# A change to a kernel

A Trainium2 kernel in Tile for eight cores. Each change is traced through the code before it is run; then its result is given, and at the end why.

## The inputs

From the reference program:

~~~python
D_MODEL = 1024
BATCH = 1
SEQ = 512
DEPTH = 2
N_MIXERS = 2
HEAD_DIM = 64
N_HEADS = D_MODEL // HEAD_DIM
FOX_HEADS = N_HEADS
DSA_Q_HEADS = N_HEADS
DSA_KV_HEADS = 4
GROUP = DSA_Q_HEADS // DSA_KV_HEADS
IDX_HEADS = 8
IDX_DIM = 64
TOPK_MAX = 256
Q_BLOCK = 128
D_FF = 2816
CONV_WIDTH = 3
EPS = 1e-6
FORGET_BIAS = 3.0
N_FOX_LAYERS = (DEPTH + 1) // 2
N_DSA_LAYERS = DEPTH // 2
FOX_IN = 3 * FOX_HEADS * HEAD_DIM + FOX_HEADS
DSA_QW = DSA_Q_HEADS * HEAD_DIM
DSA_KVW = DSA_KV_HEADS * HEAD_DIM
DSA_SPLITS = [DSA_QW, DSA_QW + DSA_KVW, DSA_QW + 2 * DSA_KVW,
              DSA_QW + 2 * DSA_KVW + IDX_HEADS * IDX_DIM,
              DSA_QW + 2 * DSA_KVW + IDX_HEADS * IDX_DIM + IDX_DIM]
DSA_IN = DSA_SPLITS[-1] + IDX_HEADS
kernel_name = 'hybrid_fox_dsa_convffn'
_drawn_inputs = setup_float32
def setup_float32(seed: int = 0) -> dict:
    key = jax.random.key(0)
    ks = jax.random.split(key, 24)
    f32 = jnp.float32
    def dense(k, shape, fan_in, mult=1.0):
        return jax.random.normal(k, shape, f32) * (mult * fan_in ** -0.5)
    def gain(k, shape):
        return 1.0 + 0.02 * jax.random.normal(k, shape, f32)
    return {
        'x': jax.random.normal(ks[0], (BATCH, SEQ, D_MODEL), f32),
        'c': jax.random.normal(ks[1], (BATCH, D_MODEL), f32),
        'w_ada': dense(ks[2], (DEPTH, D_MODEL, 6 * D_MODEL), D_MODEL, 0.5),
        'b_ada': 0.01 * jax.random.normal(ks[3], (DEPTH, 6 * D_MODEL), f32),
        'g_norm_mix': gain(ks[4], (DEPTH, D_MODEL)),
        'g_norm_ffn': gain(ks[5], (DEPTH, D_MODEL)),
        'fox_w_in': dense(ks[6], (N_FOX_LAYERS, D_MODEL, FOX_IN), D_MODEL),
        'fox_b_f': FORGET_BIAS + 0.1 * jax.random.normal(ks[7], (N_FOX_LAYERS, FOX_HEADS), f32),
        'fox_g_q': gain(ks[8], (N_FOX_LAYERS, HEAD_DIM)),
        'fox_g_k': gain(ks[9], (N_FOX_LAYERS, HEAD_DIM)),
        'fox_w_out': dense(ks[10], (N_FOX_LAYERS, FOX_HEADS * HEAD_DIM, D_MODEL), FOX_HEADS * HEAD_DIM),
        'dsa_w_in': dense(ks[11], (N_DSA_LAYERS, D_MODEL, DSA_IN), D_MODEL),
        'dsa_g_q': gain(ks[12], (N_DSA_LAYERS, HEAD_DIM)),
        'dsa_g_k': gain(ks[13], (N_DSA_LAYERS, HEAD_DIM)),
        'dsa_g_kidx': gain(ks[14], (N_DSA_LAYERS, IDX_DIM)),
        'dsa_w_out': dense(ks[15], (N_DSA_LAYERS, DSA_QW, D_MODEL), DSA_QW),
        'ffn_w_up': dense(ks[16], (DEPTH, D_MODEL, 2 * D_FF), D_MODEL),
        'ffn_conv_w': dense(ks[17], (DEPTH, CONV_WIDTH, D_FF), CONV_WIDTH),
        'ffn_conv_b': 0.01 * jax.random.normal(ks[18], (DEPTH, D_FF), f32),
        'ffn_w_down': dense(ks[19], (DEPTH, D_FF, D_MODEL), D_FF),
    }
def setup_float32(seed=0):
    import zlib
    import numpy as np
    out = dict(_drawn_inputs(seed))
    spreads = {}
    factors = {'g_norm_ffn': 3.821,
     'fox_b_f': 28.328,
     'fox_g_q': 7.79,
     'fox_g_k': 6.145,
     'dsa_g_q': 33.493,
     'dsa_g_k': 31.774,
     'dsa_g_kidx': 10.534,
     'ffn_conv_b': 5.371}
    for name, (base, spread) in spreads.items():
        noise = np.random.default_rng([zlib.crc32(name.encode()), seed]).standard_normal(out[name].shape)
        drawn = base * np.exp(spread * noise) if base else spread * noise
        out[name] = __import__('jax').numpy.asarray(drawn.astype(out[name].dtype))
    for name, factor in factors.items():
        out[name] = (out[name] * factor).astype(out[name].dtype)
    return out
def setup_inputs():
    return {k: jnp.asarray(v).astype(jnp.bfloat16) for k, v in setup_float32(0).items()}
~~~

## The kernel

This version passes the check below. Parts that the changes do not touch are left out, as marked.

~~~python
import numpy as np
import ml_dtypes
import concourse.bass as bass
from concourse import mybir
from concourse.kernels.custom_comms.mesh import tile_mesh_allgather_device, tile_mesh_alltoall_device
G = [list(range(8))]
ALL8 = ("core_a", "core_b", "hbm")
BF = mybir.dt.bfloat16
FH = mybir.dt.float16
F32 = mybir.dt.float32
ACT = mybir.ActivationFunctionType
ALU = mybir.AluOpType
AX = mybir.AxisListType
NEG = -1.0e30
def input_shard_spec():
    return {
        "c": (None, ALL8),
        "w_ada": (None, ALL8, None),
        "fox_b_f": (None, ALL8),
        "ffn_conv_w": (None, None, ALL8),
        "ffn_conv_b": (None, ALL8),
        "ffn_w_down": (None, ALL8, None),
    }
def _split3(v):
    v = np.asarray(v, np.float32)
    out = []
    for _ in range(3):
        p = v.astype(ml_dtypes.bfloat16)
        out.append(p)
        v = (v - p.astype(np.float32)).astype(np.float32)
    return out
def _constants():
    r = np.arange(128)
    ident = (r[:, None] == r[None, :]).astype(np.float32)
    blk = ((r[:, None] // 64) == (r[None, :] // 64)).astype(np.float32)
    stack2 = ((r[:, None] % 64) == np.arange(64)[None, :]).astype(np.float32)
    fh = np.concatenate([ident, np.ones((128, 128)), blk, stack2], 1).astype(np.float16)
    triu = (r[:, None] <= r[None, :]).astype(np.float32)
    causal = np.where(r[None, :] > r[:, None], NEG, 0.0)
    idst = ((r[:, None] % 64) == (r[None, :] % 64)).astype(np.float32)
    k = np.arange(512)
    khi, klo = (k // 2 * 2).astype(np.float32), (k % 2).astype(np.float32)
    krow = np.zeros((128, 512), np.float32)
    krow[0:3] = khi
    krow[3:6] = klo
    slopes = np.exp2(-8.0 * np.arange(1, 17, dtype=np.float32) / 16).astype(np.float32)
    arow = np.zeros((128, 8 * 128), np.float32)
    for j in range(2):
        for b in range(2):
            for pr in range(2):
                t = (j * 2 + b) * 2 + pr
                for i in range(2):
                    head = 8 * j + 4 * b + 2 * pr + i
                    for n, p in enumerate(_split3(slopes[head])):
                        cols = slice(t * 128 + i * 64, t * 128 + i * 64 + 64)
                        arow[n, cols] = float(p)
                        arow[3 + n, cols] = float(p)
    bf = np.concatenate([ident, np.ones((128, 128)), triu, causal, idst, krow, arow], 1).astype(ml_dtypes.bfloat16)
    sela = np.zeros((128, 128), np.float32)
    selb = np.zeros((128, 128), np.float32)
    for m in range(128):
        sela[m % 64, m] = 1
        selb[64 + m % 64, m] = 1
    f32 = np.concatenate([sela, selb], 1).astype(np.float32)
    kk = np.arange(512)[None, :]
    qq = np.arange(512)[:, None]
    cm = np.where(kk > qq, np.float32(NEG), (-kk * np.float32(1e-30)).astype(np.float32)).astype(np.float32)
    return fh, bf, f32, cm
def kernel(tc, ins, outs):
    nc = tc.nc
    out = outs[0]
    V, S, T, PE = nc.vector, nc.scalar, nc.gpsimd, nc.tensor
    c_fh, c_bf, c_f32, c_cm = _constants()
    d_fh = nc.inline_tensor(c_fh, name="cst_fh")
    d_bf = nc.inline_tensor(np.ascontiguousarray(c_bf[:, 0:640]), name="cst_bf")
    d_ka = nc.inline_tensor(np.ascontiguousarray(c_bf[:, 640:2176]), name="cst_ka")
    d_f32 = nc.inline_tensor(c_f32, name="cst_f32")
    d_cm = nc.inline_tensor(c_cm, name="cst_cm")
    FM = ((0, 128), (128, 128), (256, 96))
    from contextlib import ExitStack
    with ExitStack() as es:
        es.enter_context(tc.manual_schedule(engines={mybir.EngineType.PE, mybir.EngineType.Activation, mybir.EngineType.DVE, mybir.EngineType.SP}))
        cp = es.enter_context(tc.sbuf_pool(name="cst", bufs=1))
        wk = es.enter_context(tc.sbuf_pool(name="wk", bufs=2))
        pa = es.enter_context(tc.psum_pool(name="pa", bufs=6))
        pb = es.enter_context(tc.psum_pool(name="pb", bufs=2))
        def T1(shape, dt, name, tag=None, bufs=None):
            if tag is None:
                return cp.tile(shape, dt, name=name)
            return cp.tile(shape, dt, name=name, tag=tag, bufs=bufs or 1)
        def EX(name, shape=(128, 8, 256), dt=FH):
            return T1(list(shape), dt, name, "ex", 4)
        def gather(out_, in_, stream, pattern="R p f -> S p R f"):
            tile_mesh_allgather_device(tc, out_, in_, pattern, replica_groups=G, stream=stream)
        def PA():
            return pa.tile([128, 512], F32, name="pa", tag="pa")
        def PB(dt=FH):
            return pb.tile([128, 1024], dt, name="pb", tag="pb")
        cc0 = T1([128, 1], BF, "cc0")
        S.dma_start(out=cc0[:], in_=ins["c"][:, :].rearrange("o p -> p o"))
        vr = T1([128, 128], BF, "vr")
        S.dma_start(out=vr[0:96, :], in_=ins["b_ada"][:, :].rearrange("l (g p) -> (l g) p", p=128))
        S.dma_start(out=vr[96:112, :], in_=ins["g_norm_mix"][:, :].rearrange("l (g p) -> (l g) p", p=128))
        S.dma_start(out=vr[112:128, :], in_=ins["g_norm_ffn"][:, :].rearrange("l (g p) -> (l g) p", p=128))
        S.preload_act_table_set("silu_and_others")
        wada = T1([128, 2, 6144], BF, "wada", "w24")
        nc.sync.dma_start(out=wada[:, 0, 0:2048], in_=ins["w_ada"][0, :, 0:2048])
        xin = ins["x"][0]
        xn2 = [T1([128, 2, 1024], BF, f"xn{n}", f"yp{n}") for n in range(2)]
        xn = [xn2[t // 2][:, t % 2, :] for t in range(4)]
        for t in range(4):
            nc.sync.dma_start(out=xn[t], in_=xin[t * 128:(t + 1) * 128, :])
            if t == 1:
                fh = T1([128, 448], FH, "fh")
                nc.sync.dma_start(out=fh[:], in_=d_fh[:, :])
        spid = nc.sync.partition_id()
        vpid = nc.vector.partition_id()
        wfox = T1([128, 8, 386], BF, "wfox", "w6")
        fsrc = ins["fox_w_in"][0].rearrange("(c p) n -> p c n", p=128)
        for n in range(3):
            nc.sync.dma_start(out=wfox[:, :, n * 128:(n + 1) * 128], in_=fsrc[:, :, bass.ds(spid * 128 + n * 1024, 128)])
            if n == 0:
                nc.sync.dma_start(out=wfox[:, :, 384:386], in_=fsrc[:, :, bass.ds(spid * 2 + 3072, 2)])
        bf = T1([128, 640], BF, "bf")
        nc.sync.dma_start(out=bf[:], in_=d_bf[:, :])
        bfv = T1([128, 2], BF, "bfv")
        nc.sync.dma_start(out=bfv[:], in_=ins["fox_b_f"][0:1, :].to_broadcast([128, 2]))
        gr = T1([5, 2, 64], BF, "gr")
        for n, k in enumerate(["fox_g_q", "fox_g_k", "dsa_g_q", "dsa_g_k", "dsa_g_kidx"]):
            nc.sync.dma_start(out=gr[n:n + 1, :, :], in_=ins[k][0:1, :].unsqueeze(1).to_broadcast([1, 2, 64]))
        cvr = T1([8, 352], BF, "cvr")
        nc.sync.dma_start(out=cvr[0:6, :], in_=ins["ffn_conv_w"][:, :, :].rearrange("l t f -> (l t) f"))
        nc.sync.dma_start(out=cvr[6:8, :], in_=ins["ffn_conv_b"][:, :])
        xo = T1([128, 4, 128], BF, "xo")
        wfo = T1([128, 8, 128], BF, "wfo", "wo")
# ... lines 136 to 138 left out
        ka = T1([128, 1536], BF, "ka")
        cmt = T1([128, 256], F32, "cmt")
        onef = T1([8, 128], F32, "onef")
        V.memset(onef[:], 1.0)
        epsc = T1([128, 2], F32, "epsc")
        V.memset(epsc[:, 0:1], 1e-6)
        V.memset(epsc[:, 1:2], 1.0)
        warm = T1([128, 512], BF, "warm")
        V.memset(warm[:], 0.0)
        sixteen = T1([128, 2, 128], FH, "sixteen")
        V.memset(sixteen[:], 0.0)
        for n in range(2):
            V.memset(sixteen[32 * n:32 * n + 2, n, :], 16.0)
        cpt = T1([128, 4, 128], FH, "cpt")
        V.memset(cpt[:], 0.0)
        mb = T1([128, 512], BF, "mb")
        T.memset(mb[:], 0.0)
        def gate(t, dep=None):
            if dep is None:
                V.memset(t, 0.0)
            else:
                V.tensor_copy(t, dep)
        def tables(name):
            S.preload_act_table_set(name)
        def load_rest_ada():
            gate(wada[0:1, 0, 2048:2049])
            for n in range(2):
                nc.sync.dma_start(out=wada[:, 0, 2048 + 2048 * n:4096 + 2048 * n], in_=ins["w_ada"][0, :, 2048 + 2048 * n:4096 + 2048 * n])
            nc.sync.dma_start(out=wfo[:], in_=ins["fox_w_out"][0].rearrange("(c p) n -> p c n", p=128)[:, :, bass.ds(spid * 128, 128)])
            nc.sync.dma_start(out=xo[:], in_=xin[:, bass.ds(spid * 128, 128)].rearrange("(t p) f -> p t f", p=128))
            for n in range(3):
                nc.sync.dma_start(out=wada[:, 1, 2048 * n:2048 + 2048 * n], in_=ins["w_ada"][1, :, 2048 * n:2048 + 2048 * n])
        def load_ffn(l):
            wup.append(wff[l][:, 0:5632].rearrange("p (c n) -> p c n", c=8))
            wdn.append(wff[l][:, 5632:8704].rearrange("p (j n) -> p j n", j=3))
            gate(wup[l][0:1, 0, 0:1])
            src = ins["ffn_w_up"][l].rearrange("(c p) n -> p c n", p=128)
            nc.sync.dma_start(out=wup[l][:, :, 0:352], in_=src[:, :, bass.ds(spid * 352, 352)])
            nc.sync.dma_start(out=wup[l][:, :, 352:704], in_=src[:, :, bass.ds(spid * 352 + 2816, 352)])
            nc.sync.dma_start(out=wdn[l][:, 0:2, :], in_=ins["ffn_w_down"][l, 0:256, :].rearrange("(j p) n -> p j n", p=128))
            nc.sync.dma_start(out=wdn[l][0:96, 2, :], in_=ins["ffn_w_down"][l, 256:352, :])
        dsrc = ins["dsa_w_in"][0].rearrange("(c p) n -> p c n", p=128)
        def load_dsa1(dep):
            gate(wds[0:1, 0, 1024:1025], dep)
            for n in range(2):
                nc.sync.dma_start(out=wds[:, 4 * n:4 * n + 4, 1024:2120], in_=dsrc[:, 4 * n:4 * n + 4, 1024:2120])
            for b in range(2):
                nc.sync.dma_start(out=cmt[64 * b:64 * b + 64, :], in_=d_cm[bass.ds(spid * 64, 64), b * 256:(b + 1) * 256])
        selw = []
        def load_dsa2(dep):
            gate(wds[0:1, 0, 0:1], dep)
            selw.extend([T1([128, 128], F32, "sela", "f32a"), T1([128, 128], F32, "selb", "f32b")])
            for n in range(2):
                nc.sync.dma_start(out=wds[:, 4 * n:4 * n + 4, 0:1024], in_=dsrc[:, 4 * n:4 * n + 4, 0:1024])
            nc.sync.dma_start(out=ka[:], in_=d_ka[:, :])
            nc.sync.dma_start(out=selw[0][:], in_=d_f32[:, 0:128])
            nc.sync.dma_start(out=selw[1][:], in_=d_f32[:, 128:256])
        wdo = T1([128, 8, 128], BF, "wdo", "wo")
        osrc = ins["dsa_w_out"][0].rearrange("(j b i d) n -> b d j i n", j=2, b=2, i=4, d=64)
        def load_late():
            wff.append(T1([128, 8 * 704 + 3072], BF, "wff1", "w24"))
            gate(wdo[0:1, 0, 0:1])
            for b in range(2):
                for j in range(2):
                    nc.sync.dma_start(out=wdo[64 * b:64 * b + 64, 4 * j:4 * j + 4, :], in_=osrc[b, :, j, :, bass.ds(spid * 128, 128)])
            load_ffn(1)
        idh, oneh, blkh, stk = fh[:, 0:128], fh[:, 128:256], fh[:, 256:384], fh[:, 384:448]
        idb, oneb, triu, caus, idst = (bf[:, n * 128:(n + 1) * 128] for n in range(5))
        krow, arow = ka[:, 0:512], ka[:, 512:1536]
        def mm(o, l, r, start=True, stop=True):
            return PE.matmul(o, lhsT=l, rhs=r, start=start, stop=stop)
        cs = T1([128, 1], F32, "cs")
        S.activation(out=cs[:], in_=cc0[:], func=ACT.Silu)
        tables("natural_log_exp_and_others")
        cc = T1([128, 2], FH, "cc")
        V.tensor_copy(cc[:, 0:1], cs[:])
        V.tensor_tensor(out=cc[:, 1:2], in0=cs[:], in1=cc[:, 0:1], op=ALU.subtract)
        mod = T1([128, 96], F32, "mod")
        vec = T1([128, 128], F32, "vec")
        def matvec_part(part, blocks, at):
            ps = PA()
            m = len(blocks)
            for i, g in enumerate(blocks):
                mm(ps[:, 2 * i:2 * i + 2], wada[:, g // 48, (g % 48) * 128:(g % 48 + 1) * 128], cc[:])
            V.tensor_reduce(out=part[:, at:at + m], in_=ps[:, 0:2 * m].rearrange("p (n t) -> p n t", t=2), op=ALU.add, axis=AX.X)
        def matvec_send(blocks, tag, part=None):
            n = len(blocks)
            if part is None:
                part = T1([128, n], F32, "modp" + tag)
                matvec_part(part, blocks, 0)
            allp = T1([128, 8, n], F32, "moda" + tag)
            gather(allp[:], part[:], "m")
            return blocks, allp, tag
        def matvec_take(h, eng=V):
            blocks, allp, tag = h
            n = len(blocks)
            s = T1([128, n], F32, "mods" + tag)
            V.tensor_reduce(out=s[:], in_=allp[:].rearrange("p r n -> p n r"), op=ALU.add, axis=AX.X)
            eng.tensor_tensor(out=mod[:, blocks[0]:blocks[0] + n], in0=s[:], in1=vec[:, blocks[0]:blocks[0] + n], op=ALU.add)
        mva = matvec_send(list(range(0, 16)), "a")
        def keep_clock(n, ps=None):
            if n == 0:
                return
            ps = ps if ps is not None else PA()
            for _ in range(n):
                mm(ps[:], warm[:, 0:128], warm[:])
        keep_clock(7)
        def rsqrt_small(o, i, scale, eps):
            S.activation(out=o, in_=i, func=ACT.Ln, scale=scale, bias=eps)
            S.activation(out=o, in_=o, func=ACT.Exp, scale=-0.5)
        ss = T1([128, 4], F32, "ss")
        ri0 = T1([128, 4], F32, "ri0")
        dg0 = T1([128, 4, 128], FH, "dg0", "at")
        for t in range(4):
            junk = wk.tile([128, 1024], BF, name="junk", tag="rs")
            if t % 2 == 0:
                S.activation(out=junk[:], in_=xn[t], func=ACT.Square, accum_out=ss[:, t:t + 1])
            else:
                V.tensor_tensor_reduce(out=junk[:], in0=xn[t], in1=xn[t], scale=1.0, scalar=0.0, op0=ALU.mult, op1=ALU.add, accum_out=ss[:, t:t + 1])
        rsqrt_small(ri0[:], ss[:], 1.0 / 1024, epsc[:, 0:1])
        pv = PA()
# ... lines 260 to 265 left out
        a0 = T1([128, 8], F32, "a0")
        V.scalar_tensor_tensor(out=a0[:], in0=mod[:, 8:16], scalar=1.0, in1=vec[:, 96:104], op0=ALU.add, op1=ALU.mult)
        for t in range(4):
            V.tensor_scalar(out=dg0[:, t, :], in0=idh, scalar1=ri0[:, t:t + 1], scalar2=None, op0=ALU.mult)
# ... lines 270 to 275 left out
        def fox_qk(c):
            mm(pq[:], wfox[:, c, 0:128], hT[:, c, :], c == 0, c == 7)
            mm(pk_[:], wfox[:, c, 128:256], hT[:, c, :], c == 0, c == 7)
            for t in range(4):
                mm(pf[:, 2 * t:2 * t + 2], hT[:, c, t * 128:(t + 1) * 128], wfox[:, c, 384:386], c + t == 0, c == 7 and t == 3)
        for c in range(8):
# ... lines 282 to 284 left out
            if c % 2 == 0:
                S.activation(out=hT[:, c, :], in_=pt[:], func=ACT.Identity, scale=a0[:, c:c + 1], bias=mod[:, c:c + 1])
            else:
                V.tensor_scalar(out=hT[:, c, :], in0=pt[:], scalar1=a0[:, c:c + 1], scalar2=mod[:, c:c + 1], op0=ALU.mult, op1=ALU.add)
            if c >= 3:
                fox_qk(c - 3)
# ... lines 291 to 294 left out
        def norm_square(ps, n=512):
            sq = wk.tile([128, 512], FH, name="sq", tag="sq")
            S.activation(out=sq[:, 0:n], in_=ps, func=ACT.Square, scale=0.25)
            return sq
        def norm_sum(sq, n=512):
            p2 = PA()
            mm(p2[:, 0:n], blkh, sq[:, 0:n])
            return p2
        def norm_scale(ps, p2, o, g, n=512, eng=None, pad=None):
            rs = wk.tile([128, 512], F32, name="rs", tag="rs")
            S.activation(out=rs[:, 0:n], in_=p2[:, 0:n], func=ACT.Ln, scale=0.25, bias=epsc[:, 0:1])
            S.activation(out=rs[:, 0:n], in_=rs[:, 0:n], func=ACT.Exp, scale=-0.5)
            if pad is not None:
                gp = wk.tile([128, 512], F32, name="gp", tag="gp", bufs=1)
                S.activation(out=gp[:], in_=ps, func=ACT.Copy, scale=g)
                for b in range(2):
                    hs = slice(64 * b, 64 * b + 64)
                    eng.tensor_tensor(out=pad[hs, b, :], in0=gp[hs, :], in1=rs[hs, :], op=ALU.mult)
                return
            if len(o.shape) == 3:
# ... lines 315 to 320 left out
            else:
                gp = wk.tile([128, 512], F32, name="gp", tag="gp", bufs=1)
                gv = gp[:, 0:n].rearrange("p (a b) -> p a b", a=o.shape[1]) if len(o.shape) == 3 else gp[:, 0:n]
                S.activation(out=gv, in_=ps, func=ACT.Copy, scale=g)
                eng.tensor_tensor(out=o, in0=gv, in1=rv, op=ALU.mult)
        def normheads(ps, o, g, n=512, eng=None):
            norm_scale(ps, norm_sum(norm_square(ps, n), n), o, g, n, eng)
# ... lines 328 to 330 left out
        def fox_v(c):
            for t in range(4):
                mm(pvv[:, t * 128:t * 128 + 128], hT[:, c, t * 128:(t + 1) * 128], wfox[:, c, 256:384], c + t == 0, c == 7 and t == 3)
# ... lines 334 to 338 left out
        V.tensor_scalar(out=gains[:, 0:1], in0=gains[:, 0:1], scalar1=0.125, scalar2=None, op0=ALU.mult)
        V.tensor_tensor(out=fl[:], in0=pf[:, 0:8].rearrange("p (t n) -> p t n", n=2), in1=bfv[:].unsqueeze(1).to_broadcast([128, 4, 2]), op=ALU.add)
        lf = T1([128, 4, 2], F32, "lf")
        le = T1([128, 4, 2], F32, "le")
        V.scalar_tensor_tensor(out=le[:], in0=fl[:], scalar=-1.0, in1=fl[:], op0=ALU.mult, op1=ALU.max)
        S.activation(out=le[:], in_=le[:], func=ACT.Exp, scale=-1.0)
        S.activation(out=le[:], in_=le[:], func=ACT.Ln, bias=epsc[:, 1:2])
        V.scalar_tensor_tensor(out=lf[:], in0=fl[:], scalar=0.0, in1=le[:], op0=ALU.min, op1=ALU.subtract)
        lfp = T1([128, 4, 2, 2], FH, "lfp")
        V.tensor_scalar(out=lfp[:, :, 0, :], in0=lf[:], scalar1=-0.0625, scalar2=None, op0=ALU.mult)
        V.scalar_tensor_tensor(out=lfp[:, :, 1, :], in0=lf[:], scalar=-0.0625, in1=lfp[:, :, 0, :], op0=ALU.mult, op1=ALU.subtract)
# ... lines 350 to 360 left out
        ncum = T1([128, 4, 2], F32, "ncum")
        V.tensor_reduce(out=ncum[:], in_=pcum[:, 0:16].rearrange("p (t a b) -> p t b a", t=4, a=2), op=ALU.add, axis=AX.X)
        cv = cpt[:].rearrange("p t (h n) -> p t h n", h=4)[:, :, 0:2, :]
        V.tensor_copy(cv[:, :, :, 0], ncum[:])
        V.tensor_tensor(out=cv[:, :, :, 1], in0=ncum[:], in1=cv[:, :, :, 0], op=ALU.subtract)
# ... lines 366 to 372 left out
        S.copy(out=vf[:].rearrange("p t n -> p (t n)"), in_=pvv[:])
        late = {"b": matvec_send(list(range(16, 48)), "b")}
        def attention(items, scores, bias, width, vtile, finish, hooks, fill, pre=3, tail=0):
            n_i = len(items)
            st = [dict() for _ in items]
            def q(i):
                st[i]["ps"] = PA()
                if i >= 3:
                    keep_clock(fill(i), st[i]["ps"])
                scores(items[i], st[i]["ps"])
            def a(i):
                ps = st[i]["ps"]
                n = width(items[i])
                bias(items[i], ps)
                nm = wk.tile([128, 1], F32, name="nm", tag="nm", bufs=4)
                V.tensor_reduce(out=nm[:], in_=ps[:, 0:n], op=ALU.max, axis=AX.X, negate=True)
                p = wk.tile([128, 512], FH, name="pe", tag="pe", bufs=4)
                sm = wk.tile([128, 1], F32, name="sm", tag="sm", bufs=6)
                S.activation(out=p[:, 0:n], in_=ps[:, 0:n], func=ACT.Exp, bias=nm[:], accum_out=sm[:])
                st[i].update(p=p, sm=sm, n=n)
            def b(i):
# ... lines 394 to 397 left out
                pT = wk.tile([128, 512], FH, name="pT", tag="pT", bufs=3)
# ... lines 399 to 402 left out
                rc = wk.tile([128, 1], F32, name="rc", tag="rc", bufs=4)
# ... lines 404 to 406 left out
            def c(i):
                hf = i % 2
                if hf == 0:
                    po[0] = PA()
                    ob[0] = wk.tile([128, 128], FH, name="ob", tag="ob", bufs=2)
                nk = st[i]["n"] // 128
                for kb in range(nk):
                    mm(po[0][:, 64 * hf:64 * hf + 64], st[i]["pT"][:, kb * 128:kb * 128 + 128], vtile(items[i], kb), kb == 0, kb == nk - 1)
                V.tensor_scalar(out=ob[0][:, 64 * hf:64 * hf + 64], in0=po[0][:, 64 * hf:64 * hf + 64], scalar1=st[i]["rc"][:], scalar2=None, op0=ALU.mult)
                st[i]["ob"] = ob[0]
            def d(i):
                pd = PB()
                PE.transpose(pd[:, 0:128], st[i]["ob"][:], idh)
                finish(items[i], pd[:, 0:128])
# ... lines 421 to 448 left out
        def fox_scores(it, ps):
            t, h = it
            n = (t + 1) * 128
            hs = slice(64 * h, 64 * h + 64)
            mm(ps[:, 0:n], qn[hs, t * 128:n], kn[hs, 0:n], True, False)
        def fox_bias(it, ps):
            t, h = it
            n = (t + 1) * 128
            mm(ps[:, t * 128:n], idb, caus, False, False)
            mm(ps[:, 0:n], sixteen[:, h, :], augk[:, 0:n], False, True)
        def fox_finish(it, pd):
            t, h = it
            V.tensor_copy(oT[:, t * 128:(t + 1) * 128], pd)
            if t == 1:
                gather(og[0][:], oT[:, 0:256], "A")
            elif t > 1:
                gather(og[t - 1][:, :, 0:128], oT[:, t * 128:(t + 1) * 128], "BC"[t - 2])
        own = T1([128, 2, 6], F32, "own")
# ... lines 467 to 472 left out
        def own_mods(l, eng=V):
            pid = vpid
            eng.tensor_copy(own[:, l, :], mod[:, l * 48:l * 48 + 48].rearrange("p (g r) -> p g r", r=8)[:, :, bass.ds(pid, 1)].rearrange("p g r -> p (g r)"))
            for n in range(2):
                eng.tensor_scalar(out=aown[:, 2 * n + l:2 * n + l + 1], in0=own[:, l, 3 * n + 1:3 * n + 2], scalar1=1.0, scalar2=gown[:, 2 * n + l:2 * n + l + 1], op0=ALU.add, op1=ALU.mult)
            eng.tensor_copy(shf[:, l, :], mod[:, l * 48 + 24:l * 48 + 32])
        def shift_up(l, ns=range(6), ps=None):
# ... lines 480 to 491 left out
        def shift_bias(l):
            for j, (o, w) in enumerate(FM):
                V.tensor_reduce(out=bias2[0:w, l, j:j + 1], in_=cvt[0:w, j, 3 * l:3 * l + 3], op=ALU.add, axis=AX.X)
                V.scalar_tensor_tensor(out=bias2[0:w, l, j:j + 1], in0=bias2[0:w, l, j:j + 1], scalar=cup[0:w, l, j:j + 1], in1=cvt[0:w, j, 6 + l:7 + l], op0=ALU.mult, op1=ALU.add)
        def hook_x():
            V.tensor_scalar(out=gains[:, 2:3], in0=gains[:, 2:3], scalar1=0.125, scalar2=None, op0=ALU.mult)
            for n, (o, w) in enumerate(FM):
                V.tensor_copy(cvt[0:w, n, :], pg[0:w, 8 + n * 8:16 + n * 8])
            pt = PB(BF)
            for t in range(4):
                PE.transpose(pt[:, t * 128:(t + 1) * 128], xo[:, t, :], idb)
            V.tensor_copy(xT[:], pt[:, 0:512])
            V.tensor_copy(gown[:], vec[:, 96:128].rearrange("p (g r) -> p g r", r=8)[:, :, bass.ds(vpid, 1)].rearrange("p g r -> p (g r)"))
        partc = T1([128, 48], F32, "modpc")
        def hook_mvc(i):
            matvec_part(partc, list(range(48 + 16 * i, 64 + 16 * i)), 16 * i)
        def hook_own():
            matvec_take(late["b"])
# ... lines 510 to 512 left out
        HF = (slice(0, 256), slice(256, 512))
        def resid(ps, xt, xnew, gt, hf):
            V.scalar_tensor_tensor(out=xnew[:, HF[hf]], in0=ps, scalar=gt, in1=xt[:, HF[hf]], op0=ALU.mult, op1=ALU.add)
        def norm_send(xt, a_col, hf, name, ug=None, stat=None):
            u = wk.tile([128, 256], FH, name="u", tag="u", bufs=2)
            V.tensor_scalar(out=u[:], in0=xt[:, HF[hf]], scalar1=a_col, scalar2=None, op0=ALU.mult)
            sq = wk.tile([128, 256], BF, name="sqb", tag="sqb", bufs=2)
            S.activation(out=sq[:], in_=xt[:, HF[hf]], func=ACT.Square)
            ug = EX(f"ug{name}{hf}")[:] if ug is None else ug
            d = dict(ug=ug, sq=sq, hf=hf)
            if stat:
                stat()
                norm_stat(d)
            gather(ug, u[:], "AB"[hf])
            return d
        def norm_stat(d, fill=0):
            keep_clock(fill)
            ps = PA()
            mm(ps[0:1, 0:256], oneb[:, 0:1], d["sq"][:])
            row = wk.tile([1, 256], F32, name="row", tag="row", bufs=2)
            V.tensor_copy(row[:], ps[0:1, 0:256])
            d["rows"] = wk.tile([8, 256], F32, name="rows", tag="rows", bufs=2)
            gather(d["rows"][:], row[:], d.get("stream") or "s" + "AB"[d["hf"]], "R p f -> S (R p) f")
        def norm_take(d, dt, rbc=None):
            rows = d["rows"]
            ps = PA()
            mm(ps[:, 0:256], onef[:], rows[:])
            ln = wk.tile([128, 256], F32, name="ln", tag="ln", bufs=1)
            S.activation(out=ln[:], in_=ps[:, 0:256], func=ACT.Ln, scale=1.0 / 1024, bias=epsc[:, 0:1])
            rbc = wk.tile([128, 256], dt, name="rbc", tag="rbcf", bufs=2)[:] if rbc is None else rbc
            S.activation(out=rbc, in_=ln[:], func=ACT.Exp, scale=-0.5)
            d["rbc"] = rbc
        class Ffn:
            def __init__(self, l):
                self.l = l
                self.asb = []
                for j in range(3):
                    asb = T1([128, 514], FH, f"asb{l}{j}", f"asb{j}")
                    w = FM[j][1]
                    V.tensor_scalar(out=asb[0:w, 0:2], in0=cup[0:w, l, j:j + 1].to_broadcast([w, 2]), scalar1=-1.0, scalar2=None, op0=ALU.mult)
                    self.asb.append(asb)
                self.at = T1([128, 3, 512], FH, f"at{l}", "at")
                self.yp = [T1([128, 8, 256], FH, f"yp{l}{h}", f"yp{h}") for h in range(2)]
                self.yr = [None, None]
                self.st = [None, None]
            def set(self, hf, d):
                self.st[hf] = d
            def up(self, hf, j, g):
                ug = self.st[hf]["ug"]
                o, w = FM[j]
                o += 352 * g
                ps = PA()
                for c in range(8):
                    mm(ps[0:w, 0:256], wup[self.l][:, c, o:o + w], ug[:, c, :], c == 0, c == 7)
                return ps
            def up_a(self, hf, hooks={}):
                l = self.l
                self.acc = []
                for j, (o, w) in enumerate(FM):
# ... lines 572 to 577 left out
                    acc = wk.tile([128, 256], F32, name="acc", tag="acc", bufs=3)
# ... lines 579 to 582 left out
                    v, k = tap(2)
                    S.activation(out=acc[0:w, :], in_=v if hf == 0 else ps[0:w, 0:256], func=ACT.Copy, scale=k)
                    for tp in (0, 1):
                        v, k = tap(tp)
                        V.scalar_tensor_tensor(out=acc[0:w, :], in0=v, scalar=k, in1=acc[0:w, :], op0=ALU.mult, op1=ALU.add)
                    self.acc.append(acc)
            def silu(self):
                self.sl = []
                for j, (o, w) in enumerate(FM):
                    sl = wk.tile([128, 256], FH, name="sl", tag="sl", bufs=3)
                    S.activation(out=sl[0:w, :], in_=self.acc[j][0:w, :], func=ACT.Silu, bias=bias2[0:w, self.l, j:j + 1])
                    self.sl.append(sl)
            def up_g(self, hf):
                l, rbc = self.l, self.st[hf]["rbc"]
                sls = self.sl
                for j, (o, w) in enumerate(FM):
                    pgt = self.up(hf, j, 1)
                    src = pgt[0:w, 0:256]
                    if hf == 0:
                        gr_ = wk.tile([128, 256], F32, name="gr_", tag="gr_", bufs=2)
                        V.tensor_tensor(out=gr_[0:w, :], in0=src, in1=rbc[0:w, :], op=ALU.mult)
                        src = gr_[0:w, :]
                    V.scalar_tensor_tensor(out=self.at[0:w, j, HF[hf]], in0=src, scalar=cup[0:w, l, 3 + j:4 + j], in1=sls[j][0:w, :], op0=ALU.add, op1=ALU.mult)
            def down(self, hf, hooks={}):
                for s2 in range(4):
# ... lines 608 to 621 left out
            def down_tile(self, t):
                sl_ = slice(256 + 128 * t, 384 + 128 * t)
                for s2 in range(2):
                    ps = PA()
# ... lines 626 to 639 left out
            def total(self, hf, xt, xnew):
                ps = PA()
                for r in range(8):
                    mm(ps[:, 0:256], idh, self.yr[hf][:, r, :], r == 0, r == 7)
                resid(ps[:, 0:256], xt, xnew, own[:, self.l, 5:6], hf)
        x1 = T1([128, 512], F32, "x1", "xT", 3)
        sent = [None, None]
        def y_fox(hf, mid=None):
            ps = PA()
            for u in range(1 + hf):
                n = 256 >> hf
                for c in range(8):
                    mm(ps[:, u * n:u * n + n], wfo[:, c, :], og[hf + u][:, c, 0:n], c == 0, c == 7)
            if mid:
                mid()
            resid(ps[:, 0:256], xT, x1, own[:, 0, 2:3], hf)
            sent[hf] = norm_send(x1, aown[:, 2:3], hf, "f0")
# ... lines 657 to 664 left out
        def ffn_body(f, first, second, after=None):
            f.set(0, first)
            f.set(1, second)
            def take_second():
                norm_take(second, F32)
                ug, rbc = second["ug"], second["rbc"]
                for g in range(2):
                    gs = slice(4 * g, 4 * g + 4)
                    T.tensor_tensor(out=ug[:, gs, :], in0=ug[:, gs, :], in1=rbc[:].unsqueeze(1).to_broadcast([128, 4, 256]), op=ALU.mult)
                tables("silu_and_others")
# ... lines 675 to 692 left out
        def total0():
            f0.total(0, x1, x2)
            sent[0] = norm_send(x2, aown[:, 1:2], 0, "d", ugd[:, :, HF[0]])
        yt = [f0.down_tile(0)]
        total0()
        yt.append(f0.down_tile(1))
        u1 = wk.tile([128, 256], FH, name="u", tag="u", bufs=2)
        sq1 = wk.tile([128, 256], BF, name="sqb", tag="sqb", bufs=2)
        def total_tile(t):
            cs_, cu = slice(256 + 128 * t, 384 + 128 * t), slice(128 * t, 128 * t + 128)
            ps = PA()
            for r in range(8):
                mm(ps[:, 0:128], idh, yt[t][:, r, 0:128], r == 0, r == 7)
            V.scalar_tensor_tensor(out=x2[:, cs_], in0=ps[:, 0:128], scalar=own[:, 0, 5:6], in1=x1[:, cs_], op0=ALU.mult, op1=ALU.add)
            V.tensor_scalar(out=u1[:, cu], in0=x2[:, cs_], scalar1=aown[:, 1:2], scalar2=None, op0=ALU.mult)
            S.activation(out=sq1[:, cu], in_=x2[:, cs_], func=ACT.Square)
            gather(ugd[:, :, cs_], u1[:, cu], "BD"[t])
        norm_stat(sent[0])
# ... lines 711 to 726 left out
        def mul_h(hf, d, eng):
            for g in range(2):
                gs = slice(4 * g, 4 * g + 4)
                eng.tensor_tensor(out=h[:, gs, HF[hf]], in0=d["ug"][:, gs, :], in1=d["rbc"].unsqueeze(1).to_broadcast([128, 4, 256]), op=ALU.mult)
        def index_keys(hf):
            ps = PA()
            for c in range(8):
                mm(ps[:, 0:256], wki[:, c, :], ugd[:, c, HF[hf]], c == 0, c == 7)
            return ps
        def index_square(hf, ps):
            kraw = wk.tile([128, 256], F32, name="kraw", tag="gr_", bufs=2)
            V.tensor_tensor(out=kraw[:], in0=ps[:, 0:256], in1=rbd[:, HF[hf]], op=ALU.mult)
            sq = wk.tile([128, 512], FH, name="sq", tag="sq")
            S.activation(out=sq[:, 0:256], in_=kraw[:], func=ACT.Square, scale=0.25, bias=cki[:, 1:2])
            return kraw, sq
        def index_rsqrt(p2):
            rs = wk.tile([128, 512], F32, name="rs", tag="rs")
            S.activation(out=rs[:, 0:256], in_=p2[:, 0:256], func=ACT.Ln, scale=0.25, bias=epsc[:, 0:1])
            S.activation(out=rs[:, 0:256], in_=rs[:, 0:256], func=ACT.Exp, scale=-0.5)
            return rs
        def index_scale(hf, kraw, rs):
            V.scalar_tensor_tensor(out=kin[:, HF[hf]], in0=kraw[:], scalar=cki[:, 0:1], in1=rs[:, 0:256], op0=ALU.add, op1=ALU.mult)
        def keys(hf, js=(0, 1), ps=None):
            ps = ps or PA()
            for j in js:
                o = ps[:, j * 256:j * 256 + 256]
                for c in range(8):
                    mm(o, wds[:, c, 1024 + j * 128:1024 + (j + 1) * 128], h[:, c, HF[hf]], c == 0, False)
                mm(o, crow[:, j * 128:(j + 1) * 128], ones2[:], False, True)
            return ps
        def values(hf, us=(0, 1), ps=None):
            ps = ps or PA()
            for u in us:
                t = 2 * hf + u
                o = ps[:, u * 256:u * 256 + 256]
                for c in range(8):
                    mm(o, h[:, c, t * 128:(t + 1) * 128], wds[:, c, 1280:1536], c == 0, False)
                mm(o, ones2[:, 0:128], crow[:, 256:512], False, True)
            return ps
        def values_out(hf, ps):
            S.copy(out=v1[:, 2 * hf:2 * hf + 2, :].rearrange("p a b -> p (a b)"), in_=ps[:])
# ... lines 768 to 772 left out
        ps = PA()
# ... lines 774 to 776 left out
        V.tensor_scalar(out=cki[:, 1:2], in0=cki[:, 0:1], scalar1=0.25, scalar2=None, op0=ALU.mult)
        pki0 = index_keys(0)
        S.copy(out=crow[0:1, :], in_=pcr[0:1, :])
        kraw0, sqi0 = index_square(0, pki0)
        mul_h(0, sent[0], T)
        keep_clock(2)
        norm_take(sent[1], FH, rbd[:, HF[1]])
        p2i0 = norm_sum(sqi0, 256)
        rsi0 = index_rsqrt(p2i0)
        pki1 = index_keys(1)
        kraw1, sqi1 = index_square(1, pki1)
        hod = T1([128, 8, 64], FH, "hod")
        own_tok = bass.ds(vpid * 64, 64)
        V.tensor_tensor(out=hod[:], in0=ugd[:, :, own_tok], in1=rbd[:, own_tok].unsqueeze(1).to_broadcast([128, 8, 64]), op=ALU.mult)
        V.tensor_tensor(out=hod[:], in0=hod[:], in1=sh1[:].unsqueeze(2).to_broadcast([128, 8, 64]), op=ALU.add)
        index_scale(0, kraw0, rsi0)
        load_dsa2(sent[1]["rbc"][0:1, 0:1])
        keep_clock(3)
        rsi1 = index_rsqrt(norm_sum(sqi1, 256))
        keep_clock(2)
        index_scale(1, kraw1, rsi1)
        ho = [hod[:, c, :] for c in range(8)]
        qiT = T1([128, 4, 64], FH, "qiT")
        for m2 in range(2):
            ps = PA()
            for m in (2 * m2, 2 * m2 + 1):
                for c in range(8):
                    mm(ps[:, m * 64:m * 64 + 64], wds[:, c, 1536 + m * 128:1536 + (m + 1) * 128], ho[c], c == 0, c == 7)
            S.activation(out=qiT[:, 2 * m2:2 * m2 + 2, :].rearrange("p m q -> p (m q)"), in_=ps[:, 128 * m2:128 * m2 + 128], func=ACT.Copy, scale=gains[:, 4:5])
        ps = PA()
        for b in range(2):
            for c in range(8):
                mm(ps[64 * b:64 * b + 64, 0:8], ho[c], wds[:, c, 2112:2120], c == 0, c == 7)
        w2 = T1([128, 4], F32, "w2")
        wsc = float(8 ** -0.5 * 64 ** -0.5)
        pw = ps[:, 0:8].rearrange("p (a b) -> p a b", b=2)
        for b in range(2):
            V.tensor_scalar(out=w2[64 * b:64 * b + 64, :], in0=pw[64 * b:64 * b + 64, :, b], scalar1=wsc, scalar2=None, op0=ALU.mult)
        wsel = T1([128, 4, 64], FH, "wsel")
        for m in range(4):
            V.tensor_scalar(out=wsel[:, m, :], in0=stk, scalar1=w2[:, m:m + 1], scalar2=None, op0=ALU.mult)
        rel = T1([128, 4, 512], FH, "rel", "w6")
        for m in range(4):
            ps = PA()
            for b in range(2):
                sl_ = slice(64 * b, 64 * b + 64)
                mm(ps[sl_, :], qiT[sl_, m, :], kin[sl_, :])
            if m % 2 == 0:
                S.activation(out=rel[:, m, :], in_=ps[:], func=ACT.Relu)
            else:
                V.tensor_scalar(out=rel[:, m, :], in0=ps[:], scalar1=0.0, scalar2=None, op0=ALU.max)
        psc = PA()
        for b in range(2):
            for m in range(4):
                mm(psc[64 * b:64 * b + 64, 0:256], wsel[:, m, :], rel[:, m, b * 256:(b + 1) * 256], m == 0, m == 3)
        pkk0 = keys(0, (0, 1))
        mul_h(1, sent[1], T)
        load_late()
        sc0 = T1([128, 256], F32, "sc0")
        V.tensor_tensor(out=sc0[:], in0=psc[:, 0:256], in1=cmt[:], op=ALU.add)
        scw = T1([128, 256], F32, "scw")
        top = T1([128, 128], F32, "top")
        qn1 = T1([128, 2, 512], FH, "qn1")
        T.memset(qn1[:], 0.0)
        def rounds(lo, hi):
            for r in range(lo, hi):
                cur = sc0 if r == 0 else scw
                V.max(out=top[:, r * 8:(r + 1) * 8], in_=cur[:])
                if r < 15:
                    V.match_replace(out=scw[:], in_to_replace=top[:, r * 8:(r + 1) * 8], in_values=cur[:], imm_value=-3.0e38)
        sqk0 = norm_square(pkk0[:])
        pkk = keys(1)
        sqk1 = norm_square(pkk[:])
        norm_scale(pkk0[:], norm_sum(sqk0), kn1[:, :, 0:256], gains[:, 3:4], eng=T)
        pq1 = PA()
        for j in range(2):
            for i in range(4):
                t = j * 4 + i
                for c in range(8):
                    for b in range(2):
                        hd = (8 * j + 4 * b + i) * 64
                        mm(pq1[64 * b:64 * b + 64, t * 64:t * 64 + 64], wds[:, c, hd:hd + 64], ho[c], c == 0, c == 7)
        p2k1 = norm_sum(sqk1)
        sqq = norm_square(pq1[:])
        norm_scale(pkk[:], p2k1, kn1[:, :, 256:512], gains[:, 3:4], eng=T)
        pv0 = values(0)
        norm_scale(pq1[:], norm_sum(sqq), None, gains[:, 2:3], eng=T, pad=qn1)
        pv1 = values(1)
        values_out(0, pv0)
        values_out(1, pv1)
        rounds(0, 16)
        shift_up(1)
        oT1 = T1([128, 512], FH, "oT1", "oT")
        og1 = [EX("og10"), EX("og11"), EX("og12")]
        def dsa_scores(it, ps):
            j, pr, b = it
            t = (j * 2 + b) * 2 + pr
            mm(ps[:], qn1[:, b, (j * 4 + 2 * pr) * 64:(j * 4 + 2 * pr + 2) * 64], kn1[:, j, :], True, False)
            mm(ps[:], arow[:, t * 128:(t + 1) * 128], krow, False, False)
        def dsa_bias(it, ps):
            mm(ps[:], idst, mb[:], False, True)
        def dsa_finish(it, pd):
            j, pr, b = it
            V.tensor_copy(oT1[:, (2 * j + pr) * 128:(2 * j + pr + 1) * 128], pd)
            if j == 1:
                gather(og1[1 + pr][:, :, 0:128], oT1[:, (2 + pr) * 128:(3 + pr) * 128], "BC"[pr])
            elif pr == 1:
                gather(og1[0][:], oT1[:, 0:256], "A")
        dsa_run = attention([(j, pr, b) for j in range(2) for pr in range(2) for b in range(2)], dsa_scores, dsa_bias, lambda it: 512,
                            lambda it, kb: v1[:, kb, (2 * it[0] + it[2]) * 64:(2 * it[0] + it[2] + 1) * 64], dsa_finish, {}, lambda i: 0, 2, 1)
        psel = PA()
        mm(psel[:, 0:128], selw[0][:], top[:])
        mm(psel[:, 128:256], selw[1][:], top[:])
        keep_clock(3)
        ab = T1([128, 128], F32, "ab")
        V.tensor_copy(ab[:], psel[:, 0:128])
        mx = T1([128, 128], F32, "mx")
        V.scalar_tensor_tensor(out=mx[:], in0=psel[:, 128:256][:, ::-1], scalar=-1e29, in1=ab[:], op0=ALU.max, op1=ALU.max)
        th = T1([128, 1], F32, "th")
        V.tensor_reduce(out=th[:], in_=mx[:], op=ALU.min, axis=AX.X)
        for b in range(2):
            hs = slice(64 * b, 64 * b + 64)
            V.tensor_scalar(out=mb[hs, b * 256:(b + 1) * 256], in0=sc0[hs, :], scalar1=th[hs, :], scalar2=NEG, op0=ALU.is_lt, op1=ALU.mult)
        dsa_run()
        py = [PA(), PA()]
        def y_dsa(j, hf):
            for t in range(4):
                src = og1[0][:, :, 64 * t:64 * t + 64] if j == 0 else og1[1 + t // 2][:, :, 64 * (t % 2):64 * (t % 2) + 64]
                mm(py[hf][:, 0:256], wdo[:, 4 * j + t, :], src[:, 4 * hf:4 * hf + 4, :], j + t == 0, j * t == 3)
        for hf in range(2):
            y_dsa(0, hf)
        keep_clock(4)
        shift_bias(1)
        f1 = Ffn(1)
        x3 = T1([128, 512], F32, "x3", "xT", 3)
        for hf in range(2):
            y_dsa(1, hf)
            if hf:
                norm_stat(sent[0])
            resid(py[hf][:, 0:256], x2, x3, own[:, 1, 2:3], hf)
            sent[hf] = norm_send(x3, aown[:, 3:4], hf, "f1")
        keep_clock(3)
        norm_stat(sent[1])
        idf = T1([128, 128], F32, "idf", "f32a")
        V.tensor_copy(idf[:], idh)
        dgt = T1([128, 128], FH, "dgt", "oT")
        V.tensor_scalar(out=dgt[:], in0=idh, scalar1=own[:, 1, 5:6], scalar2=None, op0=ALU.mult)
        ffn_body(f1, *sent)
        def out_base(hf, ts):
            po = PA()
            for t in ts:
                mm(po[:, t * 128:(t + 1) * 128], x3[:, 256 * hf + t * 128:256 * hf + (t + 1) * 128], idf[:], t == ts[0], False)
            return po
        def output(hf, po, ts, src, stream):
            n = len(ts)
            for t in ts:
                for r in range(8):
                    mm(po[:, t * 128:(t + 1) * 128], src[:, r, (t - ts[0]) * 128:(t - ts[0] + 1) * 128], dgt[:], False, t == ts[-1] and r == 7)
            xq = wk.tile([128, 2, 128], BF, name="xq", tag="xq")
            V.tensor_copy(xq[:, 0:n, :].rearrange("p t f -> p (t f)"), po[:, ts[0] * 128:(ts[0] + n) * 128])
            fin = T1([128, 2, 8, 128], BF, f"fin{hf}{ts[0]}", "ex", 4)
            gather(fin[:, 0:n, :, :], xq[:, 0:n, :], stream, "R p t f -> S p t R f")
            row = 256 * hf + 128 * ts[0]
            nc.sync.dma_start(out=out[0, row:row + 128 * n, :].rearrange("(t p) f -> p t f", p=128), in_=fin[:, 0:n, :, :].rearrange("p t r f -> p t (r f)"))
        po0 = out_base(0, [0, 1])
        yt0 = f1.down_tile(0)
        output(0, po0, [0, 1], f1.yr[0], "A")
        yt1 = f1.down_tile(1)
# ... lines 945 to 949 left out
~~~

## The check

Each version is built for the chip and then run in the instruction-level simulator with its race detector on. The run must end, and the outputs must be finite and agree with the reference within bounds. A version can fail by a data race, a semaphore race, a deadlock, NaN or inf, wrong values, a read of memory that it has not written, or a refusal by the build. The simulator fills memory that was never written with NaN and refuses most reads of bytes that still belong to an earlier tile. Tile gives a tile its slot at its first write; tiles of one tag take their slots in the order in which the code first writes them, while other ready work may be reordered; a deadlock over slots is found when the kernel is built. The race detector takes semaphore waits and drains, with what follows from them, as order. Queue order serves between TensorE's matmuls and transposes, except in the row-tile case below; on another engine it does not order a compute instruction's write after an earlier compute instruction's read, whatever the distance. It also counts as data races, when nothing orders them, two engines on one PSUM bank and 32-partition quadrant, reads included; two matmuls from different row tiles of one tiling mode into one bank and quadrant; and two Pool instructions in which different Q7 cores both read or both write the same 16 partitions, the cores being counted from each operand's start partition. A wait on an engine's compute instruction covers its earlier compute instructions. Most reads of SBUF or PSUM bytes last written under another tensor's name are refused, padding included.

## Change 1, to the kernel above

~~~diff
--- before.py
+++ after.py
@@ -821,7 +821,10 @@
             for b in range(2):
                 sl_ = slice(64 * b, 64 * b + 64)
                 mm(ps[sl_, :], qiT[sl_, m, :], kin[sl_, :])
-            if m % 2 == 0:
+            if m == 3:
+                S.activation(out=rel[:, m, 0:256], in_=ps[:, 0:256], func=ACT.Relu)
+                V.tensor_scalar(out=rel[:, m, 256:512], in0=ps[:, 256:512], scalar1=0.0, scalar2=None, op0=ALU.max)
+            elif m % 2 == 0:
                 S.activation(out=rel[:, m, :], in_=ps[:], func=ACT.Relu)
             else:
                 V.tensor_scalar(out=rel[:, m, :], in0=ps[:], scalar1=0.0, scalar2=None, op0=ALU.max)
@@ -835,6 +838,9 @@
         sc0 = T1([128, 256], F32, "sc0")
         V.tensor_tensor(out=sc0[:], in0=psc[:, 0:256], in1=cmt[:], op=ALU.add)
         scw = T1([128, 256], F32, "scw")
+        scm = T1([128, 256], F32, "scm")
+        T.tensor_scalar(out=scm[:], in0=cmt[:], scalar1=NEG / 2, scalar2=NEG, op0=ALU.is_le, op1=ALU.mult)
+        T.tensor_tensor(out=scm[:], in0=scm[:], in1=sc0[:], op=ALU.add)
         top = T1([128, 128], F32, "top")
         qn1 = T1([128, 2, 512], FH, "qn1")
         T.memset(qn1[:], 0.0)
@@ -885,18 +891,17 @@
         dsa_run = attention([(j, pr, b) for j in range(2) for pr in range(2) for b in range(2)], dsa_scores, dsa_bias, lambda it: 512,
                             lambda it, kb: v1[:, kb, (2 * it[0] + it[2]) * 64:(2 * it[0] + it[2] + 1) * 64], dsa_finish, {}, lambda i: 0, 2, 1)
         psel = PA()
-        mm(psel[:, 0:128], selw[0][:], top[:])
-        mm(psel[:, 128:256], selw[1][:], top[:])
+        for cut in (slice(0, 104), slice(104, 128)):
+            for b in range(2):
+                mm(psel[:, 128 * b + cut.start:128 * b + cut.stop], selw[b][:], top[:, cut])
         keep_clock(3)
-        ab = T1([128, 128], F32, "ab")
-        V.tensor_copy(ab[:], psel[:, 0:128])
         mx = T1([128, 128], F32, "mx")
-        V.scalar_tensor_tensor(out=mx[:], in0=psel[:, 128:256][:, ::-1], scalar=-1e29, in1=ab[:], op0=ALU.max, op1=ALU.max)
         th = T1([128, 1], F32, "th")
+        V.tensor_tensor(out=mx[:], in0=psel[:, 128:256][:, ::-1], in1=psel[:, 0:128], op=ALU.max)
         V.tensor_reduce(out=th[:], in_=mx[:], op=ALU.min, axis=AX.X)
         for b in range(2):
             hs = slice(64 * b, 64 * b + 64)
-            V.tensor_scalar(out=mb[hs, b * 256:(b + 1) * 256], in0=sc0[hs, :], scalar1=th[hs, :], scalar2=NEG, op0=ALU.is_lt, op1=ALU.mult)
+            V.tensor_scalar(out=mb[hs, b * 256:(b + 1) * 256], in0=scm[hs, :], scalar1=th[hs, :], scalar2=NEG, op0=ALU.is_lt, op1=ALU.mult)
         dsa_run()
         py = [PA(), PA()]
         def y_dsa(j, hf):
~~~

### Trace

1. The hunks, in order.
 - Relu hunk: for `m == 3` the evacuation of one PSUM bank `ps` [128,512] splits. ScalarE takes columns 0:256 and VectorE takes 256:512, both into `rel[:, 3, :]`.
 - Score hunk: a new SBUF tile `scm` [128,256] F32, written by two Pool instructions from `cmt` and `sc0`.
 - Threshold hunk, matmuls: the two 128-column matmuls into `psel` become four, of 104, 104, 24 and 24 columns.
 - Threshold hunk, merge: `ab` and its copy go, the floor `-1e29` goes, and `mx` comes from one `V.tensor_tensor` on two slices of `psel`.
 - Mask hunk: the comparison reads `scm` in place of `sc0`.

2. Relu split. For m = 0, 1, 2 the branches are as before: ScalarE, VectorE, ScalarE. For m = 3, `S.activation(out=rel[:, m, 0:256], in_=ps[:, 0:256]` and `V.tensor_scalar(out=rel[:, m, 256:512], in0=ps[:, 256:512]` read one bank over all four quadrants. Do the two reads collide? The Trainium skill's PSUM page counts two engines reading one bank and quadrant as a collision even at disjoint columns. Both go through the same tile `ps`, however, and Tile serialises two engines on the same bank within a tensor. A semaphore therefore stands between them. The outputs are disjoint, 256 FH elements each, and the later matmuls read `rel[:, m, b * 256:(b + 1) * 256]`, each after the write of the columns that it reads, by tracked dependency. All 512 columns get written.

3. The operands of `scm`. `T.tensor_scalar(out=scm[:], in0=cmt[:], ...)` reads and writes SBUF only, as Pool must. `cmt` is loaded in full by `load_dsa1`: partitions 0:64 for key half 0 and 64:128 for half 1. `sc0` is written by the VectorE add on the line above `scw`, under its own name. The second Pool instruction works in place on `scm`, with all operands starting at partition 0, so each Q7 core touches only its own 16 partitions. Its neighbours `mul_h(1, sent[1], T)` and `T.memset(qn1[:], 0.0)` touch other tiles and also start at partition 0. Waits on `sc0` and on the final `scm` are tracked by Tile. `scm` costs 1 KiB a partition and the removed `ab` gives back 512 bytes, so the growth is small.

4. The values of `scm`. An allowed key has `cmt` = -kk·1e-30, above -5e29, so the product is zero and `scm` equals `sc0`. A future key has `cmt` = -1e30, so `scm` is -1e30 plus a `sc0` of about -1e30, or -2e30. Would dropping the floor let future keys through? With a correct merge, query 0 gets `th` = -1e30, since fewer than 128 candidates are real. Then -2e30 < -1e30 masks the future key, and the real key stays. The new mask alone does replace the floor.

5. `rounds(0, 16)` still reads `sc0` and then `scw`. Round 0 takes 8 values and round 15 takes values 120 to 127, so `top` is full. A half has 256 entries and at most 120 are replaced before the last round, so -3e38 cannot enter `top`. `scm` stands outside that chain.

6. The four matmuls. Trip one writes `psel` columns 0:104 and 128:232; trip two writes 104:128 and 232:256. Together they cover 0:256 once each. All have start and stop set. Does a later `first_mm` destroy an earlier result? It clears bits over the bank, not data, and no matmul here accumulates onto an earlier one. `keep_clock(3)` draws its own `PA()` tile. The indices agree with the old layout: selector 0 in the lower 128 columns, selector 1 in the upper.

7. The merge. Before, `V.tensor_copy(ab[:], psel[:, 0:128])` brought one operand to SBUF, so the merge read PSUM through `in0` only. Now the line is `V.tensor_tensor(out=mx[:], in0=psel[:, 128:256][:, ::-1], in1=psel[:, 0:128], op=ALU.max)`. Are two PSUM tensor inputs legal? The Trainium skill's PSUM page says a VectorE instruction may take at most one tensor input from PSUM; given two, the second is read as zeros with no error. Neither input is a pointer scalar, and `max` by `tensor_tensor` is not among the exempt pairs. Both slices belong to the single PSUM tile `psel`, so nothing turns one of them into SBUF data.

8. Following the zeros. `mx` becomes max(b reversed, 0), where b is the top list of keys 256 to 511. For any query below 256 every b entry is about -1e30, so all 128 entries of `mx` are 0 and `th` = 0. For query 0 the right threshold is -1e30; for query 100 it is -1e30 as well, keeping all 101 keys; for query 200 it is the 128th of the 201 first-half scores. With 0, every allowed key whose score is negative is masked instead.

9. Can the scores be negative? They are sums of relu outputs times `w2`, a projection of the tokens by the last eight columns of `wds`, scaled by `wsc`. Nothing makes those weights positive, so both signs occur. Where all scores of an early query are negative, `mb` gives every key in its row -1e30, future keys included. `dsa_scores` and `dsa_bias` add no other causal mask, so that row attends to all 512 keys about evenly.

10. For a query such as 400, b holds 128 real scores and `mx` is b clipped at 0. `th` is then the smallest clipped second-half candidate, with the first half playing no part. The 128-key cut of the merged list is lost there too. All values stay finite. The softmax subtracts its row maximum, so even a uniformly masked row gives a finite sum.

11. Weighing. The split Relu, Pool mask and cut matmuls close on Tile's bank ordering, tracked dependencies and full column cover. One fault remains and holds on every schedule: the second PSUM operand of the merge. A refusal by the builder is the alternative form, but the Trainium skill describes a silent zero read, so the forecast is finite but wrong selection thresholds and hence wrong outputs.

Verdict before the run: it gives wrong values (chance of passing: 8 in 100).

### Result

The version was refused by the build.

~~~text
AssertionError: tensor_tensor: in0 and in1 cannot both be in PSUM; an instruction reads at most one non-scalar input from PSUM (copy one to SBUF first)
~~~

## Trying a fix

Step 7 found it: in the refused `tensor_tensor`, in0 is `psel[:, 128:256][:, ::-1]` and in1 is `psel[:, 0:128]`, both PSUM. The builder refuses the pair outright. One list must reach SBUF first; `mx` can hold it, without `ab` or the floor.

~~~diff
--- before.py
+++ after.py
@@ -898,5 +898,6 @@
         mx = T1([128, 128], F32, "mx")
         th = T1([128, 1], F32, "th")
-        V.tensor_tensor(out=mx[:], in0=psel[:, 128:256][:, ::-1], in1=psel[:, 0:128], op=ALU.max)
+        V.tensor_copy(mx[:], psel[:, 0:128])
+        V.tensor_tensor(out=mx[:], in0=psel[:, 128:256][:, ::-1], in1=mx[:], op=ALU.max)
         V.tensor_reduce(out=th[:], in_=mx[:], op=ALU.min, axis=AX.X)
         for b in range(2):
~~~

The merge now has one PSUM input, and its in-place SBUF input matches the output element for element. Without the floor, `scm` holds future keys near -2e30, below a threshold of -1e30, so they stay masked. The refusal may have hidden two risks: the Pool compare with `ALU.is_le`, and SBUF space, since `scm` adds 1024 bytes a partition against 512 from `ab`. Both look smaller than the fault removed. Chance of passing: 85 in 100.

The patched version passed the check.

The pass confirms that the merge builds and gives outputs within bounds with one PSUM input, and that the Pool compare and the space for `scm` are accepted; the patched version was not run on a chip. The patch cures the fault. It gives up the removal of the PSUM-to-SBUF copy, which returns with `mx` as its target; the floor and `ab` stay gone. The other hunks passed together with it, none tested alone.

## Why change 1 failed

A VectorE instruction may take at most one tensor input from PSUM; [P, 1] pointer scalars do not count, nor do the inputs of the `MATCH_VALUE_LOAD` pairs with `FIND_INDEX_8` and `MATCH_REPLACE_8`. The PSUM page cited in step 7 states the limit, and the builder asserts it, so nothing is simulated. Before the change, the copy into `ab` protected the merge by moving one list to SBUF.

On a chip. The build refuses this version, so no program exists and nothing reaches a chip.

The trace in hindsight. Step 7 found the exact line and the limit of one PSUM tensor input. Steps 8 to 10 then followed what silent zeros would do to the thresholds, which no run tested. The false step is 11: it named a refusal by the builder as the alternative form, then set it aside because the page describes a silent read. That page describes a chip given the instruction. The check's own text lists "a refusal by the build" among the failures, and a build comes before any simulated value.

Both operands are slices of one PSUM tile, so their memory is known when the instruction is created. A breach of an operand rule that is visible there called for a refusal by the build as the first forecast, with wrong values only if the build let it through.

The closings in steps 2 to 6 are not contradicted by the patched version, which keeps the split Relu, the `scm` mask, the dropped floor and the four cut matmuls.

To carry over. When a change removes a PSUM-to-SBUF copy ahead of a two-input VectorE instruction, check which memory each remaining tensor input lives in. If both are PSUM, and neither is a pointer scalar nor an input of one of the exempt `MATCH_VALUE_LOAD` pairs, forecast the build's refusal before working out values.
